# A change to a kernel

A Trainium2 kernel in raw Bass. Each change is traced through the code before it is run; then its result is given, and at the end why.

## The inputs

From the reference program:

~~~python
D_MODEL = 1024
BATCH = 1
SEQ = 256
DEPTH = 2
DEC_BATCH = 1
DEC_SEQ = 512
PAST_LEN = 128
GRID_W = 64
HEAD_DIM = 64
BRANCH_WIDTH = 256
N_BRANCHES = 4
NA_HEADS = 4
NA_KH_MAX = 8
NA_KW = 16
NA_QBLK_W = 16
NA_KBLK_W = NA_QBLK_W + NA_KW
ML_HEADS = 4
ML_CHUNK = 64
ML_N_GATES = 4
CONV_WIDTH = 31
ATT_Q_HEADS = 4
ATT_KV_HEADS = 2
ATT_GROUP = ATT_Q_HEADS // ATT_KV_HEADS
ATT_QBLK = 128
ROPE_THETA = 10000.0
ROPE_AXIS_DIM = HEAD_DIM // 2
MOE_GROUPS = 4
MOE_EXPERTS_PER_GROUP = 4
MOE_N_EXPERTS = MOE_GROUPS * MOE_EXPERTS_PER_GROUP
MOE_TOP_K = 2
MOE_D_EXPERT = 256
NORM_EPS = 1e-6
NEG_INF = -1e30
F32 = jnp.float32
NA_COLS = 3 * NA_HEADS * HEAD_DIM
ML_COLS = 4 * ML_HEADS * HEAD_DIM + ML_N_GATES * ML_HEADS
CONV_COLS = 2 * BRANCH_WIDTH
ATT_COLS = (ATT_Q_HEADS + 2 * ATT_KV_HEADS) * HEAD_DIM
IN_COLS = NA_COLS + ML_COLS + CONV_COLS + ATT_COLS
kernel_name = 'hybrid_bidir_encoder_na_mlstm_conv_gqa_hmoe'
~~~

The reference program's inputs, by name, type and shape:

~~~text
x_prompt: float32 [1, 256, 1024]
x_sample: float32 [1, 512, 1024]
norm_mix_g: float32 [2, 1024]
w_in: float32 [2, 1024, 2832]
na_rpb: float32 [2, 4, 15, 31]
ml_gate_b: float32 [2, 4, 4]
ml_norm_g: float32 [2, 256]
conv_dw_w: float32 [2, 31, 256]
conv_dw_b: float32 [2, 256]
conv_norm_g: float32 [2, 256]
conv_norm_b: float32 [2, 256]
att_q_norm_g: float32 [2, 64]
att_k_norm_g: float32 [2, 64]
w_branch: float32 [2, 4, 256, 1024]
w_gate: float32 [2, 1024, 4096]
b_gate: float32 [2, 4096]
w_out: float32 [2, 1024, 1024]
norm_ffn_g: float32 [2, 1024]
moe_w_group: float32 [2, 1024, 4]
moe_b_group: float32 [2, 4]
moe_w_expert: float32 [2, 1024, 4, 4]
moe_b_expert: float32 [2, 4, 4]
moe_w1: float32 [2, 16, 1024, 256]
moe_w3: float32 [2, 16, 1024, 256]
moe_w2: float32 [2, 16, 256, 1024]
final_norm_g: float32 [1024]
~~~

## The kernel

This version passes the check below. Parts that the changes do not touch are left out, as marked.

~~~python
from contextlib import ExitStack
import numpy as np
import concourse.bass as bass
from concourse import mybir
F32 = mybir.dt.float32
ALU = mybir.AluOpType
ACT = mybir.ActivationFunctionType
AX = mybir.AxisListType
P = 128
D = 1024
KD = D // P
L = 2
GROUPS = [(0, 2), (2, 4)]
T = sum(n for _, n in GROUPS)
TOK = T * P
HALF = TOK // 2
GRID = 64
HD = 64
BW = 256
HEADS = 4
TAPS = 31
PAD = TAPS // 2
NBR = 4
# ... lines 24 to 29 stand in the diff
MIX_CHUNKS = 14
CW = KD * 512
EW = KD * 2 * DE + 2 * D
SEGS = [(0, 256, 0), (256, 512, 256 + PAD)]
CONV_OUT = TOK + PAD
CONV_IN = TOK + 3 * PAD
ATT_UNITS = T * HEADS
PP_GMIX, PP_GFFN, PP_CW, PP_CB, PP_GB, PP_BG = 0, 8, 16, 78, 80, 81
# ... lines 38 to 45 stand in the diff
    def __call__(self, ins, sem=None):
        sem = self.chain if sem is None else sem
        ins.then_inc(sem, 1)
        self.n[sem.num] = self.n.get(sem.num, 0) + 1
        self.eng.wait_ge(sem, self.n[sem.num])
# ... lines 51 to 53 left out
CHUNK_NAMES = ["cv", "at", "gate0", "gate1", "gate2", "ml", "mo", "na", "nv", "gate3", "gate4", "gate5", "gate6",
# ... lines 55 to 58 left out
def schedule():
    steps, count, at = [], {}, {}
    def add(kind, *key):
        i = count.get(kind, 0)
        count[kind] = i + 1
# ... lines 64 to 112 left out
            gate()
            add("ml", g, h)
    add("mnorm")
# ... lines 116 to 122 stand in the diff
        units_of[kind] = i + 1
    last_proj = {}
    for kind, i, key in steps:
        if kind == "proj":
            last_proj[chunk_of(*key)] = i
    tt, ts_, stt = nc.vector.tensor_tensor, nc.vector.tensor_scalar, nc.vector.scalar_tensor_tensor
    reduce_, scan, activate = nc.vector.tensor_reduce, nc.vector.tensor_tensor_scan, nc.scalar.activation
    ctx = ExitStack()
    with ctx:
        def sb(name, shape):
            return ctx.enter_context(nc.sbuf_tensor(name, shape, F32))
        def once(name):
            return ctx.enter_context(nc.semaphore(name))
        layer_sems = []
        def sem(name):
            s = ctx.enter_context(nc.semaphore(name))
            layer_sems.append(s.num)
            return s
        x = sb("x", [P, T, D])
        hT = sb("hT", [P, KD, TOK])
        ring = sb("ring", [P, 2, CW])
        wide = sb("wide", [P, CW])
        reg_a = sb("reg_a", [P, 4608])
# ... lines 146 to 148 left out
        consts = sb("consts", [P, C_N])
        rows = sb("rows", [P, R_N])
        pp = sb("pp", [P, PP_N])
        prob = sb("prob", [P, 2, 512])
        probT = sb("probT", [P, 2, 512])
        outb = sb("outb", [P, 2, BW])
        am_rows = sb("am_rows", [P, TOK])
        dg = sb("dg", [P, 512])
        ones = sb("ones", [P, 4])
# ... lines 158 to 169 stand in the diff
        naqk = reg_a[:, 0:4 * TOK].rearrange("p (j t) -> p j t", j=4)
        nav = reg_a[:, 3072:4608].rearrange("p (t c) -> p t c", t=T)
        hm = reg_a[:, 0:1536].rearrange("p (t c) -> p t c", t=T)
# ... lines 173 to 177 left out
        mT = reg_b[:, 0:KD * TOK].rearrange("p (k t) -> p k t", k=KD)
        rope_tmp = oT[:, 0:3, :].rearrange("p a (b c) -> p (a b) c", c=384)
        cvt = oT[:, 0:2, :].rearrange("p a (b c) -> p (a b) c", c=BW)
# ... lines 181 to 187 stand in the diff
        am = small[:, 200:248].rearrange("p (t d h) -> p t d h", t=T, d=2)
        em = small[:, 248:296].rearrange("p (t d h) -> p t d h", t=T, d=2)
        den = small[:, 296:304].rearrange("p (d t) -> p d t", d=2)
        den2 = small[:, 304:312].rearrange("p (d t) -> p d t", d=2)
# ... lines 192 to 199 stand in the diff
        expert_in = [sem("expert_in0"), sem("expert_in1")]
        proj_mm, turn_mm, score_mm, pt_mm, pv_mm = (sem("proj_mm"), sem("turn_mm"), sem("score_mm"), sem("pt_mm"),
                                                    sem("pv_mm"))
        decay_mm, mlpv_mm = sem("decay_mm"), sem("mlpv_mm")
        a_mix, proj_ev, turn_ev, exp_done, pt_ev = (sem("a_mix"), sem("proj_ev"), sem("turn_ev"), sem("exp_done"),
                                                    sem("pt_ev"))
        gate_out = [sem("gate_out0"), sem("gate_out1")]
        ctanh_done, lsig_ln, decay_done = sem("ctanh_done"), sem("lsig_ln"), sem("decay_done")
        v_mix, glu_done, rope_done, conv_done, cz_done, cn_done = (
            sem("v_mix"), sem("glu_done"), sem("rope_done"), sem("conv_done"), sem("cz_done"), sem("cn_done"))
        max_done, head_done, score_free, bias_done = sem("max_done"), sem("head_done"), sem("score_free"), sem("bias_done")
        lsig_min, rows_done, masked, mlh_done, mn_done = (sem("lsig_min"), sem("rows_done"), sem("masked"),
                                                          sem("mlh_done"), sem("mn_done"))
        mix_var, mix_rs = sem("mix_var"), sem("mix_rs")
# ... lines 214 to 224 stand in the diff
                sp.dma_start(consts[:, :], consts_in).then_inc(inputs_in, 16)
                sp.dma_start(x[:, 0:2, :], x_prompt.rearrange("b (t p) d -> p (b t) d", p=P)).then_inc(inputs_in, 16)
                sp.dma_start(x[:, 2:6, :], x_sample.rearrange("b (t p) d -> p (b t) d", p=P)).then_inc(inputs_in, 16)
# ... lines 228 to 233 stand in the diff
                pool.wait_ge(setup_done, 3)
# ... lines 235 to 241 stand in the diff
                @block.sync
                def _(sp):
                    read_params(sp)
                    if turned is None:
                        for t in range(T):
                            sp.wait_ge(h_done, t + 1)
                            y, r = (y_prompt, t) if t < 2 else (y_sample, t - 2)
                            sp.dma_start(y[0, r * P:(r + 1) * P, :], hb[:, t % 2, :]).then_inc(stored[t % 2], 16)
                        for s in range(2):
                            sp.wait_ge(stored[s], 16 * (T // 2))
                @block.scalar
                def _(act):
                    done = Tally(act, a_chain)
                    for t in range(T):
                        done(activate(squares, x[:, t, :], ACT.Square, accum_out=msq[:, t:t + 1]),
                             sq_done if t == T - 1 else a_chain)
                @block.gpsimd
                def _(pool):
                    pool.wait_ge(var_done, 1)
                    nc.gpsimd.tensor_tensor(rstd[:, 0:T], msq[:, 8:8 + T], nhalf[:, 0:T], ALU.pow).then_inc(rs_done, 1)
                @block.vector
                def _(dve):
# ... lines 264 to 277 stand in the diff
                    scale(0)
                    for t in range(T):
                        if t + 1 < T:
# ... lines 281 to 286 stand in the diff
                               ALU.mult).then_inc(ht_ev, 1)
                if turned is None:
                    return
                @block.tensor
                def _(pe):
                    for t in range(T):
                        pe.wait_ge(h_done, t + 1)
                        for q in range(2):
                            if t >= 2:
# ... lines 296 to 302 stand in the diff
                         ).then_inc(chunk_in[c % 2], 16)
        def wait_chunk(pe, c):
            pe.wait_ge(chunk_in[c % 2], 16 * (c // 2 + 1))
# ... lines 306 to 311 left out
        def mix_tensor(pe):
            def proj(i, name, u):
# ... lines 314 to 318 left out
                for k in range(KD):
                    st = dict(start=(k == 0), stop=(k == KD - 1))
                    if name in ("cv", "na", "ml", "mg", "gate"):
                        j, hf = (u // 2 % 4, u % 2) if name != "mg" else (2, u)
                        mm = nc.tensor.matmul(bank[i % 2][:, 0:HALF], w[:, k, j * P:(j + 1) * P],
                                              hT[:, k, hf * HALF:(hf + 1) * HALF], **st)
                    else:
                        n = BW if name == "mo" else 512
                        mm = nc.tensor.matmul(bank[i % 2][:, 0:n], hT[:, k, u * P:(u + 1) * P], w[:, k, 0:n], **st)
# ... lines 328 to 425 left out
        def mix_scalar(act):
# ... lines 427 to 463 left out
            def exp(i, name, tile, h):
                S = GROUPS[tile_group(tile)][1] * P
# ... lines 466 to 472 left out
            def ptrans(i, name, tile, h):
                S = GROUPS[tile_group(tile)][1] * P
# ... lines 475 to 501 left out
            def decay(i, g, h, d):
                first, n = GROUPS[g]
                S = n * P
# ... lines 505 to 527 left out
        def mix_vector(dve):
# ... lines 529 to 563 left out
            def score(i, name, tile, h):
                S = GROUPS[tile_group(tile)][1] * P
# ... lines 566 to 581 left out
                if h == 0 and (name, tile) not in (("at", 0), ("at", 1)):
                    prev = (name, tile - 2) if tile >= 2 else ("at", tile + 4)
# ... lines 584 to 626 left out
            def decay(i, g, h, d):
                n = GROUPS[g][1]
                S = n * P
# ... lines 630 to 635 left out
            def ml(i, g, h):
                nonlocal s_next
                first, n = GROUPS[g]
                S = n * P
# ... lines 640 to 681 left out
                def _(sp):
                    for c in range(MIX_CHUNKS):
                        if c >= 2:
                            sp.wait_ge(proj_mm, last_proj[c - 2] + 1)
                        load_chunk(sp, layer, c)
                        if c == 1:
                            sp.dma_start(wide[:, :], bias_in[bass.ds(layer, 1)].rearrange("a p n -> (a p) n")
                                         ).then_inc(bias_in_sem, 16)
                @block.gpsimd
                def _(pool):
                    for r, n in enumerate([36, T, 24]):
                        pool.wait_ge(mix_var, r + 1)
                        nc.gpsimd.tensor_tensor(rstd[:, 0:n], msq[:, 0:n], nhalf[:, 0:n], ALU.pow).then_inc(mix_rs, 1)
# ... lines 695 to 697 left out
        def merge(layer):
# ... lines 699 to 702 left out
            with nc.Block() as block:
                @block.sync
                def _(sp):
                    for c in range(2):
                        sp.dma_start((wide[:, :], reg_a[:, 0:CW])[c], wb[bass.ds(layer * 2 + c, 1)]
                                     .rearrange("a p n -> (a p) n")).then_inc(wb_in[c], 16)
                    for s in range(2):
                        sp.wait_ge(gate_out[s], 16 * GATE_UNITS // 4)
                    for m in range(KD):
                        if m >= 2:
                            sp.wait_ge(gated, 8 * (m - 1))
                        sp.dma_start(ring[:, m % 2, 0:NBR * TOK].rearrange("p (n t) -> p n t", n=NBR),
                                     gate_dram[NBR * m:NBR * (m + 1)].rearrange("n p t -> p n t")
                                     ).then_inc(gates_back[m % 2], 16)
                    sp.dma_start(wr_sb[:, :, :].rearrange("p k n -> p (k n)"),
                                 wr[bass.ds(layer, 1)].rearrange("a p n -> (a p) n")).then_inc(wr_in, 16)
                    for c in range(MIX_CHUNKS, CHUNKS):
                        sp.wait_ge(gated, 8 * (KD - 1 + c - MIX_CHUNKS))
                        load_chunk(sp, layer, c)
                @block.tensor
                def _(pe):
                    for q, (m, n, hf) in enumerate(units):
# ... lines 725 to 727 left out
                        for k in range(2):
                            mm = nc.tensor.matmul(bank[q % 8][:, 0:HALF],
# ... lines 730 to 733 left out
                    for o in range(2 * T):
# ... lines 735 to 739 left out
                        for k in range(KD):
                            mm = nc.tensor.matmul(bank[o % 4][:, :], mT[:, k, t * P:(t + 1) * P], w[:, k, :],
                                                  start=(k == 0), stop=(k == KD - 1))
                        mm.then_inc(out_mm, 1)
# ... lines 744 to 749 stand in the diff
                        gate = ring[:, m % 2, n * TOK + hf * HALF:n * TOK + (hf + 1) * HALF]
                        to, tmp = mT[:, m, half[hf]], dg[:, 0:HALF]
                        done(stt(tmp if n else to, gate, 1.0, bank[q % 8][:, 0:HALF], ALU.add, ALU.mult), gated)
                        if n:
                            done(tt(to, to, tmp, ALU.add), merged if n == NBR - 1 else None)
                    for o in range(2 * T):
                        c, t = o // T, o % T
                        dve.wait_ge(out_mm, o + 1)
# ... lines 758 to 787 stand in the diff
                    pe.wait_ge(wr_in, 16)
                    for t in range(T):
                        for k in range(KD):
# ... lines 791 to 857 stand in the diff
                    done(reduce_(ein, prod.rearrange("p t g j -> p t j g"), AX.X, ALU.add))
                    done(reduce_(top1, ein, AX.X, ALU.max))
                    first_of(ein, top1, first1)
# ... lines 861 to 894 stand in the diff
                sp.dma_start(rows[:, :], rows_in[bass.ds(layer, 1), :].to_broadcast([P, R_N])).then_inc(params_in, 16)
# ... lines 896 to 901 stand in the diff
            return read
        with nc.Fori(0, L) as layer:
            normalised("norm1", read_layer_params(layer), PP_GMIX, sem)
            mix(layer)
            merge(layer)
            normalised("norm2", read_first_experts(layer), PP_GFFN, sem)
            experts(layer)
            first, last = min(layer_sems), max(layer_sems)
            assert last - first + 1 == len(layer_sems)
# ... lines 911 to 914 left out
def constants():
    c = np.zeros((P, C_N), np.float32)
    c[:, C_ID:C_ID + P] = np.eye(P)
    p = np.arange(P)
    inv = np.float32(10000.0) ** (-np.arange(0, HD // 2, 2, dtype=np.float32) / np.float32(HD // 2))
    for tile in range(T):
        tok = (tile - GROUPS[tile_group(tile)][0]) * P + p
        pos = np.stack([tok // GRID, tok % GRID], -1).astype(np.float32)
        ang = (pos[:, :, None] * inv.astype(np.float32)).astype(np.float32)
        cos, sin = np.cos(ang), np.sin(ang)
        c[:, C_COS + HD * tile:C_COS + HD * (tile + 1)] = np.concatenate([cos, cos], -1).reshape(P, HD)
        c[:, C_SIN + HD * tile:C_SIN + HD * (tile + 1)] = np.concatenate([-sin, sin], -1).reshape(P, HD)
    q, k = (p % GRID)[:, None], np.arange(GRID)[None]
    start = np.clip(q - 8, 0, GRID - 16)
    c[:, C_WIN:C_WIN + GRID] = np.where((k >= start) & (k < start + 16), 0.0, NEG)
# ... lines 930 to 936 stand in the diff
    w = a["w_in"]
    na, ml, gt, cv, at = 0, 768, 768 + 1024, 768 + 1040, 768 + 1040 + 512
    last = np.zeros((L, D, 512), w.dtype)
# ... lines 940 to 951 left out
    wd = np.stack([kp(chunks[name]) for name in CHUNK_NAMES], 1).reshape(L * CHUNKS, P, CW)
    wb = a["w_branch"].reshape(L, NBR, 2, P, 2, 512).transpose(0, 4, 3, 1, 2, 5).reshape(L * 2, P, CW)
    w13 = np.concatenate([a["moe_w1"], a["moe_w3"]], 3).reshape(L * NE, D, 2 * DE)
    w2 = a["moe_w2"].reshape(L * NE, 2, P, D).transpose(0, 2, 1, 3).reshape(L * NE, P, 2 * D)
    we = np.concatenate([kp(w13), w2], 2)
    wr = kp(np.concatenate([a["moe_w_group"], a["moe_w_expert"].reshape(L, D, NE)], 2))
    turned = lambda v, n: v.reshape(L, n, P).transpose(0, 2, 1)
# ... lines 959 to 968 left out
    side = np.arange(2)[:, None]
    r = np.clip(np.arange(16)[None] - side, 0, 14)
# ... lines 971 to 977 stand in the diff
    nc = bacc.Bacc("TRN2", target_bir_lowering=False, num_devices=1)
    arrays, args = {}, []
    for name, a in laid_out({k: np.asarray(v) for k, v in inputs.items()}).items():
        a = np.ascontiguousarray(a)
# ... lines 982 to 987 stand in the diff
    program(nc, *args)
    r = run_bass_kernel_spmd(nc, [arrays], core_ids=[0])
    return tuple(r.results[0][name] for name in outs)
~~~

## The check

Each version is built for the chip and then run in the instruction-level simulator with its race detector on. The run must end, and the outputs must be finite and agree with the reference within bounds. A version can fail by a data race, a semaphore race, a deadlock, NaN or inf, wrong values, a read of memory that it has not written, or a refusal by the build. The simulator fills memory that was never written with NaN and refuses most reads of bytes that still belong to an earlier tile.

## Change 1, to the kernel above

~~~diff
--- before.py
+++ after.py
@@ -24,6 +24,10 @@
 NG = 4
 NE = 16
 DE = 256
+TOP = 2
+SPARE = 12
+assert TOP * TOK // (P + 1) <= SPARE
+BLOCKS = NE + SPARE
 EPS = 1e-6
 NEG = -1e30
 CHUNKS = 16
@@ -38,8 +42,8 @@
 PP_N = 113
 R_ATT, R_ML, R_CG, R_CB, R_MOE = 0, 384, 640, 896, 1152
 R_N = 1172
-C_ID, C_COS, C_SIN, C_WIN, C_TRI, C_IOTA = 0, 128, 512, 896, 960, 1216
-C_N = 1220
+C_ID, C_COS, C_SIN, C_WIN, C_TRI, C_IOTA, C_E128, C_BEFORE = 0, 128, 512, 896, 960, 1216, 1228, 1244
+C_N = 1372
 class Tally:
     def __init__(self, eng, chain):
         self.eng, self.chain, self.n = eng, chain, {}
@@ -116,7 +120,7 @@
     turns("ml")
     assert next(gates_left, None) is None
     return steps, at
-def program(nc, x_prompt, x_sample, wd, wb, we, wr, pp_in, rows_in, fin_in, bias_in, consts_in, gate_dram, y_prompt, y_sample):
+def program(nc, x_prompt, x_sample, wd, wb, we, wr, pp_in, rows_in, fin_in, bias_in, ffn_in, consts_in, gate_dram, blocks, y_prompt, y_sample):
     steps, at = schedule()
     units_of = {}
     for kind, i, key in steps:
@@ -158,12 +162,16 @@
         gbuf = sb("gbuf", [P, 2, TOK])
         wr_sb = sb("wr_sb", [P, KD, NG + NE])
         small = sb("small", [P, 1024])
+        slots = ctx.enter_context(nc.sbuf_tensor("slots", [P, T * TOP], mybir.dt.uint32))
+        table = ctx.enter_context(nc.sbuf_tensor("table", [P, SPARE + 1], mybir.dt.int32))
         ident = consts[:, C_ID:C_ID + P]
         cos = consts[:, C_COS:C_COS + 384].rearrange("p (t d) -> p t d", t=T)
         sin = consts[:, C_SIN:C_SIN + 384].rearrange("p (t d) -> p t d", t=T)
         win = consts[:, C_WIN:C_WIN + GRID]
         tri = consts[:, C_TRI:C_TRI + 256].rearrange("p (d t) -> p d t", d=2)
-        iota4 = consts[:, C_IOTA:C_IOTA + 4]
+        iota = consts[:, C_IOTA:C_IOTA + SPARE]
+        e128 = consts[:, C_E128:C_E128 + NE]
+        before = consts[:, C_BEFORE:C_BEFORE + P]
         cvag = reg_a[:, 0:4 * TOK].rearrange("p (j t) -> p j t", j=4)
         cvy = reg_a[:, 0:2 * CONV_OUT].rearrange("p (j t) -> p j t", j=2)
         cvz = reg_a[:, 3072:4608].rearrange("p (t c) -> p t c", t=T)
@@ -181,7 +189,7 @@
         top_rows, sum_rows = oT[:, 2, :], oT[:, 3, :]
         bias_tab = wide[:, :].rearrange("p (h r c) -> p h r c", h=HEADS, r=16)
         mlw = wide[:, :].rearrange("p (d j t) -> p d j t", d=2, j=4)
-        tanh_buf = [prob[:, 0, 0:HALF], prob[:, 1, 0:HALF], probT[:, 0, 0:HALF], probT[:, 1, 0:HALF]]
+        h_rows = ring[:, :, :].rearrange("p a b -> p (a b)")[:, 0:T * D].rearrange("p (t d) -> p t d", t=T)
         slot_w = [oT[:, :, :].rearrange("p a b -> p (a b)")[:, 0:EW], reg_b[:, 0:EW]]
         msq, rstd, nhalf = small[:, 0:64], small[:, 64:128], small[:, 128:192]
         negm, rsum, rrec = small[:, 192:194], small[:, 194:196], small[:, 196:197]
@@ -192,8 +200,9 @@
         lmean = small[:, 312:318]
         bg_half = small[:, 320:352]
         rt = small[:, 352:1024]
-        comb = small[:, 928:1024].rearrange("p (t e) -> p t e", t=T)
         bank = [ctx.enter_context(nc.psum_tensor(f"bank{i}", [P, 512], F32)) for i in range(8)]
+        rows_init = once("rows_init")
+        scattered, gathered = once("scattered"), [once(f"gathered{t}") for t in range(T)]
         inputs_in, setup_done, stored = once("inputs_in"), once("setup_done"), [once("stored0"), once("stored1")]
         chunk_in = [sem("chunk_in0"), sem("chunk_in1")]
         params_in, bias_in_sem, wb_in, wr_in = sem("params_in"), sem("bias_in"), [sem("wb_in0"), sem("wb_in1")], sem("wr_in")
@@ -214,11 +223,15 @@
         v_merge, bgh_done, branch_mm = sem("v_merge"), sem("bgh_done"), sem("branch_mm")
         gates_back = [sem("gates_back0"), sem("gates_back1")]
         gated, merged, out_mm, out_ev = sem("gated"), sem("merged"), sem("out_mm"), sem("out_ev")
-        v_route, route_mm, route_diff, route_exp, comb_done = (
-            sem("v_route"), sem("route_mm"), sem("route_diff"), sem("route_exp"), sem("comb_done"))
-        v_exp, up_mm, th_done, hid_done, hid_mm, hid_ev = (sem("v_exp"), sem("up_mm"), sem("th_done"), sem("hid_done"),
-                                                           sem("hid_mm"), sem("hid_ev"))
-        down_mm, y_ev = sem("down_mm"), sem("y_ev")
+        v_route, route_mm, route_diff, route_exp, assigned = (
+            sem("v_route"), sem("route_mm"), sem("route_diff"), sem("route_exp"), sem("assigned"))
+        rank_mm, slots_done, table_done, ffn_row_in = sem("rank_mm"), sem("slots_done"), sem("table_done"), sem("ffn_row")
+        block_in = [sem("block_in0"), sem("block_in1")]
+        xt_mm, xt_ev, up_mm, th_done = sem("xt_mm"), sem("xt_ev"), sem("up_mm"), sem("th_done")
+        v_exp, hid_done, hid_mm, hid_ev = sem("v_exp"), sem("hid_done"), sem("hid_mm"), sem("hid_ev")
+        down_mm, y_ev, y_out = sem("down_mm"), sem("y_ev"), [sem("y_out0"), sem("y_out1")]
+        results_out = sem("results_out")
+        y_free = sem("y_free")
         with nc.Block() as block:
             @block.sync
             def _(sp):
@@ -228,6 +241,9 @@
                 sp.wait_ge(inputs_in, 48)
             @block.gpsimd
             def _(pool):
+                pool.wait_ge(inputs_in, 48)
+                for b in range(BLOCKS):
+                    pool.dma_start(blocks[b * P:(b + 1) * P, :], x[:, b % T, :]).then_inc(rows_init, 16)
                 pool.memset(nhalf, -0.5).then_inc(setup_done, 1)
                 pool.memset(ones[:, :], 1.0).then_inc(setup_done, 1)
                 pool.memset(cvx[:, :, :], 0.0).then_inc(setup_done, 1)
@@ -235,7 +251,9 @@
         def normalised(name, read_params, turned, register):
             a_chain, sq_done, var_done, rs_done, h_done, ht_mm, ht_ev = (
                 register(f"{name}_{s}") for s in ("chain", "sq", "var", "rs", "h", "ht_mm", "ht_ev"))
-            hb = reg_a[:, 0:2 * D].rearrange("p (s d) -> p s d", s=2)
+            rows_kept = turned == PP_GFFN
+            hb = h_rows if rows_kept else reg_a[:, 0:2 * D].rearrange("p (s d) -> p s d", s=2)
+            nb = T if rows_kept else 2
             squares = reg_a[:, 2 * D:3 * D]
             gain_row = reg_a[:, 3 * D:4 * D]
             with nc.Block() as block:
@@ -264,14 +282,19 @@
                     dve.wait_ge(sq_done, 1)
                     ts_(msq[:, 8:8 + T], msq[:, 0:T], 1.0 / D, EPS, ALU.mult, ALU.add).then_inc(var_done, 1)
                     dve.wait_ge(rs_done, 1)
-                    dve.wait_ge(params_in if turned is not None else inputs_in, 32 if turned is not None else 64)
+                    if turned is None:
+                        dve.wait_ge(inputs_in, 64)
+                    elif rows_kept:
+                        dve.wait_ge(ffn_row_in, 16)
+                    else:
+                        dve.wait_ge(params_in, 32)
                     def scale(t):
-                        if t >= 2 and turned is not None:
+                        if t >= nb and turned is not None:
                             dve.wait_ge(ht_mm, 2 * (t - 1))
                         if t >= 2 and turned is None:
                             dve.wait_ge(stored[t % 2], 16 * (t // 2))
-                        if turned is None:
-                            stt(hb[:, t % 2, :], x[:, t, :], rstd[:, t:t + 1], gain_row, ALU.mult,
+                        if turned is None or rows_kept:
+                            stt(hb[:, t % nb, :], x[:, t, :], rstd[:, t:t + 1], gain_row, ALU.mult,
                                 ALU.mult).then_inc(h_done, 1)
                         else:
                             ts_(hb[:, t % 2, :], x[:, t, :], rstd[:, t:t + 1], None, ALU.mult).then_inc(h_done, 1)
@@ -281,6 +304,11 @@
                             scale(t + 1)
                         for q in range(2 if turned is not None else 0):
                             dve.wait_ge(ht_mm, 2 * t + q + 1)
+                            if rows_kept:
+                                nc.vector.tensor_copy(hT[:, 4 * q:4 * q + 4, t * P:(t + 1) * P],
+                                                      bank[(2 * t + q) % 4][:, :].rearrange("p (k c) -> p k c", k=4)
+                                                      ).then_inc(ht_ev, 1)
+                                continue
                             tt(hT[:, 4 * q:4 * q + 4, t * P:(t + 1) * P],
                                bank[(2 * t + q) % 4][:, :].rearrange("p (k c) -> p k c", k=4),
                                pp[:, turned + 4 * q:turned + 4 * q + 4].unsqueeze(2).to_broadcast([P, 4, P]),
@@ -296,7 +324,7 @@
                                 pe.wait_ge(ht_ev, 2 * t + q - 3)
                             for k in range(4):
                                 mm = nc.tensor.transpose(bank[(2 * t + q) % 4][:, k * P:(k + 1) * P],
-                                                         hb[:, t % 2, (4 * q + k) * P:(4 * q + k + 1) * P], ident)
+                                                         hb[:, t % nb, (4 * q + k) * P:(4 * q + k + 1) * P], ident)
                             mm.then_inc(ht_mm, 1)
         def load_chunk(sp, layer, c):
             sp.dma_start(ring[:, c % 2, :], wd[bass.ds(layer * CHUNKS + c, 1)].rearrange("a p n -> (a p) n")
@@ -744,6 +772,7 @@
                 @block.vector
                 def _(dve):
                     done = Tally(dve, v_merge)
+                    dve.wait_ge(rows_init, 16 * BLOCKS)
                     for q, (m, n, hf) in enumerate(units):
                         dve.wait_ge(gates_back[m % 2], 16 * (m // 2 + 1))
                         dve.wait_ge(branch_mm, q + 1)
@@ -758,30 +787,59 @@
                         xs = x[:, t, c * 512:(c + 1) * 512]
                         done(stt(xs, bank[o % 4][:, :], 0.5, xs, ALU.mult, ALU.add), out_ev)
         def experts(layer):
-            def wexp(s):
-                w13 = slot_w[s][:, 0:KD * 2 * DE].rearrange("p (k n) -> p k n", k=KD)
-                w2 = slot_w[s][:, KD * 2 * DE:EW].rearrange("p (k n) -> p k n", k=2)
-                return w13, w2
+            flat = hT[:, :, :].rearrange("p a b -> p (a b)")
+            x_in = [flat[:, s * D:(s + 1) * D] for s in range(2)]
+            xT = [flat[:, (2 + s) * D:(3 + s) * D].rearrange("p (k c) -> p k c", k=KD) for s in range(2)]
+            y_sb = [flat[:, (4 + s) * D:(5 + s) * D] for s in range(2)]
+            up_w = [slot_w[s][:, 0:KD * 2 * DE].rearrange("p (k n) -> p k n", k=KD) for s in range(2)]
+            down_w = [slot_w[s][:, KD * 2 * DE:EW].rearrange("p (k n) -> p k n", k=2) for s in range(2)]
+            hidb = [prob[:, s, 0:DE] for s in range(2)]
+            thb = [prob[:, s, DE:2 * DE] for s in range(2)]
+            hidT = [probT[:, s, 0:DE].rearrange("p (k c) -> p k c", k=2) for s in range(2)]
+            ring_flat = ring[:, :, :].rearrange("p a b -> p (a b)")
+            def y_back(t, c):
+                i = TOP * t + c
+                return ring_flat[:, i * D:(i + 1) * D] if i < 8 else wide[:, (i - 8) * D:(i - 7) * D]
             lg = rt[:, 0:120].rearrange("p (t e) -> p t e", t=T)
             g6 = lambda a: a.unsqueeze(2).to_broadcast([P, T, NG])
             col = lambda o: rt[:, o:o + T]
             four = lambda o: rt[:, o:o + 24].rearrange("p (t g) -> p t g", t=T)
             gl, el = lg[:, :, 0:NG], lg[:, :, NG:NG + NE]
             gmax, gsum, top1, top2, w1, w2, ex = (col(120 + 6 * i) for i in range(7))
-            dexp = rt[:, 168:198].rearrange("p (t c) -> p t c", t=T)
-            group1, first1, first2, ein, masked_e, cand, c4 = (four(200 + 24 * i) for i in range(7))
-            prod = rt[:, 400:496].rearrange("p (t g j) -> p t g j", t=T, g=NG)
-            nbody = 2 * T
-            hidb = [prob[:, 0, 0:DE], prob[:, 1, 0:DE]]
-            thb = [prob[:, 0, DE:2 * DE], prob[:, 1, DE:2 * DE]]
-            hidT = [probT[:, i, 0:DE].rearrange("p (k c) -> p k c", k=2) for i in range(2)]
+            group_exp, group1, first1, first2, ein, masked_e, cand = (four(168 + 24 * i) for i in range(7))
+            prod = rt[:, 336:432].rearrange("p (t g j) -> p t g j", t=T, g=NG)
+            part = lambda o, n: reg_a[:, o:o + n]
+            by_e = lambda a: a.rearrange("p (t e) -> p t e", t=T)
+            one1, one2, both, where, over = (part(96 * i, 96) for i in range(5))
+            rank, count = part(480, 96), part(576, NE)
+            spare, spare_sum, jump = part(592, NE), part(608, NE), part(624, NE)
+            slot_f = part(640, T * TOP).rearrange("p (t c) -> p t c", c=TOP)
+            below = part(656, SPARE * NE).rearrange("p (j e) -> p j e", j=SPARE)
+            table_f, more = part(848, SPARE + 1), part(864, SPARE // 2)
             with nc.Block() as block:
                 @block.sync
                 def _(sp):
-                    with sp.Fori(1, NE // 2) as e2:
-                        for s in range(2):
-                            sp.wait_ge(down_mm, e2 * nbody + s * T - T)
-                            sp.dma_start(slot_w[s], we[bass.ds(layer * NE + e2 * 2 + s, 1)]
+                    sp.wait_ge(table_done, 1)
+                    pairs = sp.value_load(table[0:1, SPARE:SPARE + 1], min_val=NE // 2 + 1, max_val=BLOCKS // 2)
+                    sp.wait_ge(scattered, layer * (16 * T * TOP) + 16 * T * TOP)
+                    def rows_of(pair, s):
+                        sp.dma_start(x_in[s], blocks.rearrange("(b p) d -> b p d", p=P)[bass.ds(pair * 2 + s, 1)]
+                                     .rearrange("a p d -> (a p) d")).then_inc(block_in[s], 16)
+                    for s in range(2):
+                        sp.dma_start(x_in[s], blocks[s * P:(s + 1) * P, :]).then_inc(block_in[s], 16)
+                    with sp.Fori(1, NE // 2) as pair:
+                        for s in range(2):
+                            sp.wait_ge(down_mm, pair * 2 + s - 1)
+                            rows_of(pair, s)
+                            sp.dma_start(slot_w[s], we[bass.ds(layer * NE + pair * 2 + s, 1)]
+                                         .rearrange("a p n -> (a p) n")).then_inc(expert_in[s], 16)
+                    with sp.Fori(NE // 2, pairs) as pair:
+                        for s in range(2):
+                            e = sp.value_load(table[0:1, bass.ds((pair - NE // 2) * 2 + s, 1)], min_val=0,
+                                              max_val=NE - 1)
+                            sp.wait_ge(down_mm, pair * 2 + s - 1)
+                            rows_of(pair, s)
+                            sp.dma_start(slot_w[s], we[bass.ds(layer * NE + e, 1)]
                                          .rearrange("a p n -> (a p) n")).then_inc(expert_in[s], 16)
                 @block.tensor
                 def _(pe):
@@ -791,67 +849,117 @@
                             mm = nc.tensor.matmul(bank[0][:, t * 20:(t + 1) * 20], hT[:, k, t * P:(t + 1) * P],
                                                   wr_sb[:, k, :], start=(k == 0), stop=(k == KD - 1))
                     mm.then_inc(route_mm, 1)
-                    pe.wait_ge(comb_done, 1)
-                    def up(e2, v):
-                        s, t = v // T, v % T
-                        if t == 0:
-                            pe.wait_ge(expert_in[s], 16 * e2 + 16)
-                        pe.wait_ge(hid_done, e2 * nbody + v + 1)
-                        for k in range(KD):
-                            mm = nc.tensor.matmul(bank[v % 2][:, :], hT[:, k, t * P:(t + 1) * P], wexp(s)[0][:, k, :],
-                                                  start=(k == 0), stop=(k == KD - 1))
-                        mm.then_inc(up_mm, 1)
-                    def down(e2, v):
-                        s = v // T
-                        pe.wait_ge(hid_done, e2 * nbody + v + 3)
-                        pe.wait_ge(hid_ev, e2 * nbody + v + 1)
-                        for k in range(2):
-                            mm = nc.tensor.transpose(bank[2 + v % 2][:, k * P:(k + 1) * P],
-                                                     hidb[v % 2][:, k * P:(k + 1) * P], ident)
-                        mm.then_inc(hid_mm, 1)
-                        pe.wait_ge(hid_ev, e2 * nbody + v + 3)
-                        pe.wait_ge(y_ev, e2 * nbody + v + 1)
-                        for c in range(2):
+                    pe.wait_ge(assigned, 1)
+                    every = ones[:, 0:1].to_broadcast([P, P])
+                    for t in range(T + 1):
+                        o = bank[1][:, NE * t:NE * (t + 1)]
+                        for u in range(t):
+                            mm = nc.tensor.matmul(o, every, both[:, NE * u:NE * (u + 1)], start=(u == 0),
+                                                  stop=(t == T and u == T - 1))
+                        if t < T:
+                            mm = nc.tensor.matmul(o, before, both[:, NE * t:NE * (t + 1)], start=(t == 0), stop=True)
+                    mm.then_inc(rank_mm, 1)
+                    pe.wait_ge(table_done, 1)
+                    pairs = pe.value_load(table[0:1, SPARE:SPARE + 1], min_val=NE // 2 + 1, max_val=BLOCKS // 2)
+                    with pe.Fori(0, pairs) as pair:
+                        b = lambda s, more: pair * 2 + (s + more)
+                        for s in range(2):
+                            pe.wait_ge(block_in[s], pair * 16 + 16)
+                            pe.wait_ge(y_ev, b(s, 1))
+                            for k in range(KD):
+                                mm = nc.tensor.transpose(bank[2 + 2 * s + k // 4][:, (k % 4) * P:(k % 4 + 1) * P],
+                                                         x_in[s][:, k * P:(k + 1) * P], ident)
+                            mm.then_inc(xt_mm, 1)
+                        for s in range(2):
+                            pe.wait_ge(expert_in[s], pair * 16 + 16)
+                            pe.wait_ge(xt_ev, b(s, 1))
+                            pe.wait_ge(hid_done, b(s, 1))
+                            for k in range(KD):
+                                mm = nc.tensor.matmul(bank[s][:, :], xT[s][:, k, :], up_w[s][:, k, :],
+                                                      start=(k == 0), stop=(k == KD - 1))
+                            mm.then_inc(up_mm, 1)
+                        for s in range(2):
+                            pe.wait_ge(hid_done, b(s, 3))
+                            pe.wait_ge(hid_ev, b(s, 1))
                             for k in range(2):
-                                mm = nc.tensor.matmul(bank[4 + 2 * (v % 2) + c][:, :], hidT[v % 2][:, k, :],
-                                                      wexp(s)[1][:, k, c * 512:(c + 1) * 512],
-                                                      start=(k == 0), stop=(k == 1))
-                        mm.then_inc(down_mm, 1)
-                    with pe.Fori(0, NE // 2) as e2:
-                        up(e2, 0)
-                        for v in range(nbody):
-                            if v + 1 < nbody:
-                                up(e2, v + 1)
-                            down(e2, v)
+                                mm = nc.tensor.transpose(bank[6 + s][:, k * P:(k + 1) * P],
+                                                         hidb[s][:, k * P:(k + 1) * P], ident)
+                            mm.then_inc(hid_mm, 1)
+                            pe.wait_ge(hid_ev, b(s, 3))
+                            for c in range(2):
+                                for k in range(2):
+                                    mm = nc.tensor.matmul(bank[2 + 2 * s + c][:, :], hidT[s][:, k, :],
+                                                          down_w[s][:, k, c * 512:(c + 1) * 512],
+                                                          start=(k == 0), stop=(k == 1))
+                            mm.then_inc(down_mm, 1)
                 @block.scalar
                 def _(act):
                     act.wait_ge(route_diff, 1)
-                    activate(dexp[:, :, 0:NG], dexp[:, :, 0:NG], ACT.Exp).then_inc(route_exp, 1)
+                    activate(group_exp, group_exp, ACT.Exp).then_inc(route_exp, 1)
                     act.wait_ge(route_diff, 2)
                     activate(ex, ex, ACT.Exp).then_inc(route_exp, 1)
                     act.sem_inc(hid_ev, 2)
-                    with act.Fori(0, NE // 2) as e2:
-                        for v in range(nbody):
-                            act.wait_ge(up_mm, e2 * nbody + v + 1)
-                            act.wait_ge(hid_done, e2 * nbody + v + 1)
-                            activate(thb[v % 2], bank[v % 2][:, 0:DE], ACT.Tanh, scale=0.5).then_inc(th_done, 1)
-                            act.wait_ge(hid_mm, e2 * nbody + v + 1)
-                            activate(hidT[v % 2], bank[2 + v % 2][:, 0:DE].rearrange("p (k c) -> p k c", k=2),
+                    act.wait_ge(table_done, 1)
+                    pairs = act.value_load(table[0:1, SPARE:SPARE + 1], min_val=NE // 2 + 1, max_val=BLOCKS // 2)
+                    with act.Fori(0, pairs) as pair:
+                        b = lambda s, more: pair * 2 + (s + more)
+                        for s in range(2):
+                            act.wait_ge(xt_mm, b(s, 1))
+                            activate(xT[s][:, 0:4, :], bank[2 + 2 * s][:, :].rearrange("p (k c) -> p k c", k=4), ACT.Copy)
+                            activate(xT[s][:, 4:8, :], bank[3 + 2 * s][:, :].rearrange("p (k c) -> p k c", k=4),
+                                     ACT.Copy).then_inc(xt_ev, 1)
+                        for s in range(2):
+                            act.wait_ge(up_mm, b(s, 1))
+                            act.wait_ge(hid_done, b(s, 1))
+                            activate(thb[s], bank[s][:, 0:DE], ACT.Tanh, scale=0.5).then_inc(th_done, 1)
+                        for s in range(2):
+                            act.wait_ge(hid_mm, b(s, 1))
+                            activate(hidT[s], bank[6 + s][:, 0:DE].rearrange("p (k c) -> p k c", k=2),
                                      ACT.Copy).then_inc(hid_ev, 1)
+                        for s in range(2):
+                            act.wait_ge(y_ev, b(s, 3))
+                            act.dma_start(blocks.rearrange("(b p) d -> b p d", p=P)[bass.ds(pair * 2 + s, 1)]
+                                          .rearrange("a p d -> (a p) d"), y_sb[s]).then_inc(y_out[s], 16)
+                @block.gpsimd
+                def _(pool):
+                    pool.wait_ge(rows_init, 16 * BLOCKS)
+                    pool.wait_ge(slots_done, 1)
+                    for t in range(T):
+                        for c in range(TOP):
+                            i = TOP * t + c
+                            pool.indirect_dma_start(
+                                out=blocks, out_offset=bass.IndirectOffsetOnAxis(ap=slots[:, i:i + 1], axis=0),
+                                in_=h_rows[:, t, :], in_offset=None).then_inc(scattered, 16)
+                    pool.sem_inc(y_free, 2)
+                    pool.wait_ge(table_done, 1)
+                    pairs = pool.value_load(table[0:1, SPARE:SPARE + 1], min_val=NE // 2 + 1, max_val=BLOCKS // 2)
+                    with pool.Fori(0, pairs) as pair:
+                        for s in range(2):
+                            pool.wait_ge(y_out[s], pair * 16 + 16)
+                            pool.sem_inc(y_free, 1)
+                    pool.sem_inc(results_out, 1)
+                    pool.wait_ge(results_out, 1)
+                    for t in range(T):
+                        for c in range(TOP):
+                            i = TOP * t + c
+                            pool.indirect_dma_start(
+                                out=y_back(t, c), out_offset=None, in_=blocks,
+                                in_offset=bass.IndirectOffsetOnAxis(ap=slots[:, i:i + 1], axis=0)
+                            ).then_inc(gathered[t], 16)
                 @block.vector
                 def _(dve):
                     done = Tally(dve, v_route)
                     def first_of(src, best, to):
                         done(tt(cand, src, g6(best), ALU.is_equal))
                         done(ts_(cand, cand, -16.0, 16.0, ALU.mult, ALU.add))
-                        done(tt(cand, cand, iota4.unsqueeze(1).to_broadcast([P, T, NG]), ALU.add))
+                        done(tt(cand, cand, iota[:, 0:NG].unsqueeze(1).to_broadcast([P, T, NG]), ALU.add))
                         done(reduce_(ex, cand, AX.X, ALU.min))
                         done(tt(to, cand, g6(ex), ALU.is_equal))
                     dve.wait_ge(route_mm, 1)
                     done(tt(lg, bank[0][:, 0:120].rearrange("p (t e) -> p t e", t=T),
                             rows[:, R_MOE:R_MOE + 20].unsqueeze(1).to_broadcast([P, T, 20]), ALU.add))
                     done(reduce_(gmax, gl, AX.X, ALU.max))
-                    done(tt(dexp[:, :, 0:NG], gl, g6(gmax), ALU.subtract), route_diff)
+                    done(tt(group_exp, gl, g6(gmax), ALU.subtract), route_diff)
                     first_of(gl, gmax, group1)
                     by_group = group1.unsqueeze(3).to_broadcast([P, T, NG, 4])
                     done(tt(prod, el.rearrange("p t (g j) -> p t g j", g=NG), by_group, ALU.mult))
@@ -861,34 +969,65 @@
                     done(stt(masked_e, first1, NEG, ein, ALU.mult, ALU.add))
                     done(reduce_(top2, masked_e, AX.X, ALU.max))
                     first_of(masked_e, top2, first2)
+                    for one, first in ((one1, first1), (one2, first2)):
+                        done(tt(one.rearrange("p (t g j) -> p t g j", t=T, g=NG), by_group,
+                                first.unsqueeze(2).to_broadcast([P, T, NG, 4]), ALU.mult))
+                    done(tt(both, one1, one2, ALU.add), assigned)
                     dve.wait_ge(route_exp, 1)
-                    done(reduce_(gsum, dexp[:, :, 0:NG], AX.X, ALU.add))
+                    done(reduce_(gsum, group_exp, AX.X, ALU.add))
                     done(tt(ex, top2, top1, ALU.subtract), route_diff)
                     dve.wait_ge(route_exp, 2)
                     done(ts_(w1, ex, 1.0, 2.0, ALU.add, ALU.mult))
                     done(tt(w1, w1, gsum, ALU.mult))
                     done(nc.vector.reciprocal(w1, w1))
                     done(tt(w2, w1, ex, ALU.mult))
-                    done(tt(first1, first1, g6(w1), ALU.mult))
-                    done(tt(first2, first2, g6(w2), ALU.mult))
-                    done(tt(c4, first1, first2, ALU.add))
-                    done(tt(comb.rearrange("p t (g j) -> p t g j", g=NG), by_group,
-                            c4.unsqueeze(2).to_broadcast([P, T, NG, 4]), ALU.mult), comb_done)
+                    dve.wait_ge(rank_mm, 1)
+                    done(nc.vector.tensor_copy(reg_a[:, 480:592], bank[1][:, 0:112]))
+                    done(ts_(spare, count, float(P), None, ALU.is_gt))
+                    for j in range(2, T):
+                        done(stt(spare, count, float(P * j), spare, ALU.is_gt, ALU.add))
+                    done(scan(spare_sum, ones[:, 0:1].to_broadcast([P, NE]), spare, 0.0, ALU.mult, ALU.add))
+                    done(tt(jump, spare_sum, spare, ALU.subtract))
+                    done(stt(jump, jump, float(P), e128, ALU.mult, ALU.subtract))
+                    done(ts_(jump, jump, float(P * (NE - 1)), None, ALU.add))
+                    per_e = lambda a: a.unsqueeze(1).to_broadcast([P, T, NE])
+                    done(ts_(over, rank, float(P), None, ALU.is_ge))
+                    done(tt(by_e(over), by_e(over), per_e(jump), ALU.mult))
+                    done(tt(where, rank, over, ALU.add))
+                    done(tt(by_e(where), by_e(where), per_e(e128), ALU.add))
+                    for c, one in enumerate((one1, one2)):
+                        done(tt(over, one, where, ALU.mult))
+                        done(reduce_(slot_f[:, :, c], by_e(over), AX.X, ALU.add))
+                    done(nc.vector.tensor_copy(slots[:, :].rearrange("p (t c) -> p t c", c=TOP), slot_f), slots_done)
+                    done(tt(below, spare_sum.unsqueeze(1).to_broadcast([P, SPARE, NE]),
+                            iota.unsqueeze(2).to_broadcast([P, SPARE, NE]), ALU.is_le))
+                    done(reduce_(table_f[:, 0:SPARE], below, AX.X, ALU.add))
+                    done(ts_(table_f[:, 0:SPARE], table_f[:, 0:SPARE], float(NE - 1), None, ALU.min))
+                    done(ts_(more, iota[:, 0:SPARE // 2], 2.0, spare_sum[:, NE - 1:NE], ALU.mult, ALU.is_lt))
+                    done(reduce_(table_f[:, SPARE:SPARE + 1], more, AX.X, ALU.add))
+                    done(ts_(table_f[:, SPARE:SPARE + 1], table_f[:, SPARE:SPARE + 1], 1.0, float(NE // 2), ALU.max,
+                             ALU.add))
+                    done(nc.vector.tensor_copy(table[:, :], table_f), table_done)
                     dve.sem_inc(hid_done, 2)
                     dve.sem_inc(y_ev, 2)
-                    with dve.Fori(0, NE // 2) as e2:
-                        for v in range(nbody):
-                            s, t = v // T, v % T
-                            dve.wait_ge(th_done, e2 * nbody + v + 1)
-                            stt(thb[v % 2], thb[v % 2], 1.0, bank[v % 2][:, 0:DE], ALU.add, ALU.mult).then_inc(v_exp, 1)
-                            dve.wait_ge(v_exp, e2 * nbody + v + 1)
-                            stt(hidb[v % 2], bank[v % 2][:, DE:2 * DE], comb[:, t, bass.ds(e2 * 2 + s, 1)], thb[v % 2],
-                                ALU.mult, ALU.mult).then_inc(hid_done, 1)
-                            dve.wait_ge(down_mm, e2 * nbody + v + 1)
+                    pairs = dve.value_load(table[0:1, SPARE:SPARE + 1], min_val=NE // 2 + 1, max_val=BLOCKS // 2)
+                    with dve.Fori(0, pairs) as pair:
+                        b = lambda s, more: pair * 2 + (s + more)
+                        for s in range(2):
+                            dve.wait_ge(th_done, b(s, 1))
+                            stt(thb[s], thb[s], 1.0, bank[s][:, 0:DE], ALU.add, ALU.mult).then_inc(v_exp, 1)
+                            dve.wait_ge(v_exp, b(s, 1))
+                            tt(hidb[s], bank[s][:, DE:2 * DE], thb[s], ALU.mult).then_inc(hid_done, 1)
+                        for s in range(2):
+                            dve.wait_ge(down_mm, b(s, 1))
+                            dve.wait_ge(y_free, b(s, 1))
                             for c in range(2):
-                                xs = x[:, t, c * 512:(c + 1) * 512]
-                                ins = tt(xs, bank[4 + 2 * (v % 2) + c][:, :], xs, ALU.add)
+                                ins = nc.vector.tensor_copy(y_sb[s][:, c * 512:(c + 1) * 512], bank[2 + 2 * s + c][:, :])
                             ins.then_inc(y_ev, 1)
+                    for t in range(T):
+                        dve.wait_ge(gathered[t], layer * (16 * TOP) + 16 * TOP)
+                        for c, w in enumerate((w1, w2)):
+                            done(stt(x[:, t, :], y_back(t, c), w[:, t:t + 1], x[:, t, :], ALU.mult, ALU.add))
         def read_layer_params(layer):
             def read(sp):
                 sp.dma_start(pp[:, :], pp_in[bass.ds(layer, 1)].rearrange("a p n -> (a p) n")).then_inc(params_in, 16)
@@ -896,6 +1035,8 @@
             return read
         def read_first_experts(layer):
             def read(sp):
+                sp.dma_start(reg_a[:, 3 * D:4 * D], ffn_in[bass.ds(layer, 1), :].to_broadcast([P, D])
+                             ).then_inc(ffn_row_in, 16)
                 for s in range(2):
                     sp.dma_start(slot_w[s], we[bass.ds(layer * NE + s, 1)].rearrange("a p n -> (a p) n")
                                  ).then_inc(expert_in[s], 16)
@@ -930,7 +1071,9 @@
     s, t = p[:, None], p[None]
     c[:, C_TRI:C_TRI + P] = np.where(s > t, -NEG, 0.0)
     c[:, C_TRI + P:C_TRI + 2 * P] = np.where(s < t, -NEG, 0.0)
-    c[:, C_IOTA:C_IOTA + 4] = np.arange(4)
+    c[:, C_IOTA:C_IOTA + SPARE] = np.arange(SPARE)
+    c[:, C_E128:C_E128 + NE] = P * np.arange(NE)
+    c[:, C_BEFORE:C_BEFORE + P] = p[:, None] < p[None]
     return c
 def laid_out(a):
     kp = lambda w: np.moveaxis(w.reshape(w.shape[0], KD, P, -1), 1, 2).reshape(w.shape[0], P, -1)
@@ -971,7 +1114,7 @@
     bias = a["na_rpb"][:, :, r[:, :, None, None], off[None, None]]
     bias = bias.transpose(0, 2, 4, 1, 3, 5).reshape(L, P, CW)
     return dict(x_prompt=a["x_prompt"], x_sample=a["x_sample"], wd=wd, wb=wb, we=we, wr=wr, pp=pp, rows=rows,
-                fin=a["final_norm_g"].reshape(1, D), bias=bias, consts=constants())
+                fin=a["final_norm_g"].reshape(1, D), bias=bias, ffn=a["norm_ffn_g"], consts=constants())
 def kernel(**inputs):
     import concourse.bacc as bacc
     from concourse.bass_utils import run_bass_kernel_spmd
@@ -982,6 +1125,7 @@
         arrays[f"in_{name}"] = a
         args.append(nc.dram_tensor(f"in_{name}", a.shape, mybir.dt.from_np(a.dtype), kind="ExternalInput").ap())
     args.append(nc.dram_tensor("gate_dram", (KD * NBR, P, TOK), F32, kind="Internal").ap())
+    args.append(nc.dram_tensor("blocks", (BLOCKS * P, D), F32, kind="Internal").ap())
     outs = {"y_prompt": (1, 256, D), "y_sample": (1, 512, D)}
     for name, shape in outs.items():
         args.append(nc.dram_tensor(name, shape, F32, kind="ExternalOutput").ap())
~~~

### Trace

1. Hunks in order.
- Constants: TOP, SPARE=12, BLOCKS=28; consts grows to 1372 columns.
- `program` takes `ffn_in` and the DRAM tensor `blocks`.
- SBUF: `slots`, `table`; views `iota`, `e128`, `before`; `tanh_buf` and `comb` go, `h_rows` over `ring` comes.
- Semaphores: `rows_init`, `scattered`, `gathered` (once), a new expert set per layer.
- Setup: 28 Pool DMAs fill `blocks` from `x`.
- `normalised`: norm2 keeps six rows in `h_rows`, gain from `reg_a[:, 3072:4096]`.
- Merge: DVE waits `rows_init`.
- `experts`: dense loop replaced by scatter, block loop with a register bound, gather.
- - Host arrays: `ffn`, the constants; and the Internal DRAM tensor `blocks`.

2. Do the constants fit? Iota 1216..1228, e128 1228..1244, before 1244..1372 = C_N. In `reg_a`: one1 0, one2 96, both 192, where 288, over 384..480, rank 480..576, count 576..592, spare, spare_sum, jump to 640, slot_f to 652, below 656..848, table_f 848..861, more 864..870: disjoint. `rt`: 168+7*24=336, prod to 432, of 672 columns. SBUF growth is about 700 bytes; the total needs left-out lines.

3. Setup. Pool waits `inputs_in` 48, which covers all three loads, before reading `x`. Could `x` change under these DMAs? norm1 and the mix read x in the printed lines; merge writes it after `dve.wait_ge(rows_init, 16 * BLOCKS)` = 448. The scatter also waits 448. Ordered.

4. norm2. `gain_row` is written by the sync DMA and `ffn_row_in` 16 is awaited before `scale`. Squares use 2048..3072, so no overlap. `nb`=6 means no slot of `h_rows` is reused; 6*1024 = 6144 of ring's 8192. Ring's last readers are merge's output matmuls, and `out_mm` was awaited by DVE there. For `turned is None`, `rows_kept` is False and hb stays in `reg_a`. The PSUM copy needs no gain since h already carries it. `tanh_buf` might have a reader in left-out lines; no printed line reads it.

5. Rank matmuls. Does `start` in bank 1 destroy earlier groups? The Trainium skill's PSUM page says first_mm clears bits over the bank, not data. Groups run one after another: t=0 is one matmul with start; t=3 is u=0 (start), u=1, u=2, then `before` without start; t=6 is six ones-matmuls, stop at u=5. No group is open when the next one starts. With before[k,m]=k<m the result is the count of earlier tokens, and columns 96..112 hold totals on every partition. The copy takes 112 columns to 480..592, which is rank plus count.

6. Slot arithmetic. For rank 130 of expert e with first spare f, the wanted row is (16+f)*128+2. The code gives 130 + jump + 128e with jump = 128f - 128e + 1920, that is 128f + 2050. Equal. Spare thresholds 128, then 256..640 for j=2..5, cover a count of 768 (five spares). Total spares n with 128n+m ≤ 1536 and m ≥ 1 gives n ≤ 11, inside 12. Rows are therefore distinct and below 3584, as the skill's rule on unique scatter indices needs. `table` entry j counts experts with spare_sum ≤ j: the owner, or 15 after the clamp. `pairs` = 8 + max(1, ceil(total/2)), from 9 to 14; the highest table index read is (13-8)*2+1 = 11, in bounds. All 13 columns are written before `table_done`.

7. Is hT still needed when x_in, xT and y_sb take it over (6*1024 = 6144)? The sync load follows `table_done` → `rank_mm` → `assigned` → `route_mm`, so the routing matmuls are finished. It also follows `scattered` layer*192+192, all twelve DMAs. In layer 1 that is 384, the full sum.

8. Loop by hand. Preloads: hid_done=2, y_ev=2, hid_ev=2, y_free=2.
Pair 0, s=0: PE waits block_in 16 and y_ev 1, transposes to banks 2,3; ACT fills xT; PE waits expert_in 16 (from norm2), xt_ev 1, hid_done 1 and writes bank 0. Bank 0's logits were read before the DVE preload. Tanh, then DVE brings hid_done to 3; PE waits hid_done b(0,3)=3. s=1 waits 4. Hidden transpose to bank 6, hid_ev 3, down into banks 2,3, after ACT emptied them.
Pair 1: y_ev 3 means (0,0) was copied out; sync waits down_mm 1 before reloading x_in[0] and slot_w[0], down_mm 2 for slot 1.
Pair 5: y_ev 11 for s=0 is 2 plus nine copies, through (4,0). The last possible pair, 13: sync waits 26 and 27, block_in 224.
Each slot's previous user is covered by these counts.

9. Could y_sb be overwritten while the store runs? DVE in pair 1, s=0 waits y_free 3: two preloaded plus one after y_out[0] ≥ 16. The second store on the same semaphore needs that copy, so two increments never overlap. ACT waits y_ev b(s,3), e.g. 3 for the first store: the copy is complete.

10. Cycle of waits? ACT's order is xT both, tanh both, hidT both, stores. PE's is transposes both, up both, hidden/down per s. DVE does hidden both, then copies. PE's wait for hid_ev b(0,3) needs only hid_mm of s=0, which ACT handles before s=1. DVE's y_free in pair p needs ACT's stores of p-1, and ACT has issued them already. Pool only follows y_out. No cycle appears.

11. Stored y versus reads in `blocks`: the store of block n follows its down, its transpose and its load; other blocks are other rows. The gather follows the last y_out of both slots, and scatter sources in ring are finished by the scattered → load → y_out chain, so y_back 0..7 may overwrite h_rows; 8..11 fill wide's 4096, whose last reader was merge. DVE waits gathered[t] at layer*32+32, two full DMAs. Unused rows hold finite values from `rows_init` or earlier results.

12. Legality. GpSimd touches no PSUM and DMAs stay in DRAM/SBUF. The DVE statistics pass through `done` waits. `once` names are all created before the first `sem` or not between them, so the contiguity assert holds on printed lines. Added semaphores number about twenty.

13. Values: w1 = 1/(2(1+ex)gsum) keeps the tanh half, w2 = w1*ex; x gains w1*y1 + w2*y2, linear in hidden, as the old comb was.

14. No fault was found. The riskiest new access is the in-place reuse of `blocks` under register-held indices, closed by `pool.wait_ge(y_out[s], pair * 16 + 16)` and the `scattered` wait. Residual doubt lies with builder support for loop bounds loaded on PE and with left-out readers. The forecast is a pass.

Verdict before the run: it passes the check (chance of passing: 75 in 100).

### Result

The version passed the check.

## Why change 1 passed

A near version failed with a semaphore race:

~~~text
SemaphoreRace: Pool (I-6517) drains, which waits for semaphore $166 scattered to reach 384, the software DGE's count for the DMAs it queued on it, but the semaphore is at 192 after being decremented or cleared without a dma_reset: on hardware Pool is still waiting (dma_reset the semaphore before clearing it).
~~~

From that version to this one:

~~~diff
--- before.py
+++ after.py
@@ -203,4 +203,5 @@
         bank = [ctx.enter_context(nc.psum_tensor(f"bank{i}", [P, 512], F32)) for i in range(8)]
         rows_init = once("rows_init")
+        scattered, gathered = once("scattered"), [once(f"gathered{t}") for t in range(T)]
         inputs_in, setup_done, stored = once("inputs_in"), once("setup_done"), [once("stored0"), once("stored1")]
         chunk_in = [sem("chunk_in0"), sem("chunk_in1")]
@@ -226,5 +227,5 @@
             sem("v_route"), sem("route_mm"), sem("route_diff"), sem("route_exp"), sem("assigned"))
         rank_mm, slots_done, table_done, ffn_row_in = sem("rank_mm"), sem("slots_done"), sem("table_done"), sem("ffn_row")
-        scattered, block_in = sem("scattered"), [sem("block_in0"), sem("block_in1")]
+        block_in = [sem("block_in0"), sem("block_in1")]
         xt_mm, xt_ev, up_mm, th_done = sem("xt_mm"), sem("xt_ev"), sem("up_mm"), sem("th_done")
         v_exp, hid_done, hid_mm, hid_ev = sem("v_exp"), sem("hid_done"), sem("hid_mm"), sem("hid_ev")
@@ -232,5 +233,4 @@
         results_out = sem("results_out")
         y_free = sem("y_free")
-        gathered = [sem(f"gathered{t}") for t in range(T)]
         with nc.Block() as block:
             @block.sync
@@ -820,7 +820,7 @@
                 @block.sync
                 def _(sp):
-                    sp.wait_ge(scattered, 16 * T * TOP)
                     sp.wait_ge(table_done, 1)
                     pairs = sp.value_load(table[0:1, SPARE:SPARE + 1], min_val=NE // 2 + 1, max_val=BLOCKS // 2)
+                    sp.wait_ge(scattered, layer * (16 * T * TOP) + 16 * T * TOP)
                     def rows_of(pair, s):
                         sp.dma_start(x_in[s], blocks.rearrange("(b p) d -> b p d", p=P)[bass.ds(pair * 2 + s, 1)]
@@ -917,4 +917,8 @@
                             activate(hidT[s], bank[6 + s][:, 0:DE].rearrange("p (k c) -> p k c", k=2),
                                      ACT.Copy).then_inc(hid_ev, 1)
+                        for s in range(2):
+                            act.wait_ge(y_ev, b(s, 3))
+                            act.dma_start(blocks.rearrange("(b p) d -> b p d", p=P)[bass.ds(pair * 2 + s, 1)]
+                                          .rearrange("a p d -> (a p) d"), y_sb[s]).then_inc(y_out[s], 16)
                 @block.gpsimd
                 def _(pool):
@@ -931,8 +935,4 @@
                     pairs = pool.value_load(table[0:1, SPARE:SPARE + 1], min_val=NE // 2 + 1, max_val=BLOCKS // 2)
                     with pool.Fori(0, pairs) as pair:
-                        for s in range(2):
-                            pool.wait_ge(y_ev, pair * 2 + (s + 3))
-                            pool.dma_start(blocks.rearrange("(b p) d -> b p d", p=P)[bass.ds(pair * 2 + s, 1)]
-                                           .rearrange("a p d -> (a p) d"), y_sb[s]).then_inc(y_out[s], 16)
                         for s in range(2):
                             pool.wait_ge(y_out[s], pair * 16 + 16)
@@ -1026,5 +1026,5 @@
                             ins.then_inc(y_ev, 1)
                     for t in range(T):
-                        dve.wait_ge(gathered[t], 16 * TOP)
+                        dve.wait_ge(gathered[t], layer * (16 * TOP) + 16 * TOP)
                         for c, w in enumerate((w1, w2)):
                             done(stt(x[:, t, :], y_back(t, c), w[:, t:t + 1], x[:, t, :], ALU.mult, ALU.add))
~~~

The change puts software-DGE DMAs inside a loop over two layers, and that is where it could most easily break. Pool issues 6*2 = 12 scatters per layer, each adding 16, so 192 per layer.

In the near version `scattered` was a `sem(...)`, recorded in `layer_sems`. The printed `first, last = min(layer_sems), max(layer_sems)` suggests that this range is cleared at each layer's end; the clearing lines are left out. The message agrees: the software DGE's count expects 384, two layers' worth, but the semaphore stands at 192 after being decremented or cleared without a dma_reset. That rule comes from the message.

In this version the line is `scattered, gathered = once("scattered"), [once(f"gathered{t}") for t in range(T)]`, so neither enters `layer_sems`. The waits grow instead: `layer * (16 * T * TOP) + 16 * T * TOP` gives 192 then 384, and `gathered` 32 then 64.

`y_out` is still a layer semaphore, but its stores moved to `act.dma_start`, away from Pool's software queue. The message names only `scattered`; that `gathered` and `y_out` would have failed alike is likely, not run.

On a chip. No chip run of this version is shown, and a pass in the simulator leaves that open.

The trace in hindsight. The forecast was right. Steps 7 and 11 came nearest, with "In layer 1 that is 384, the full sum" and the `gathered` wait. No step asked what a per-layer clear does to a semaphore that Pool's DMAs count on; step 12 used `once` only for the contiguity assert. So the central risk was closed in arithmetic, not in reason.

Step 8 is false at "sync waits 26 and 27": `pair * 2 + s - 1` at pair 13 gives 25 and 26. Step 3 is false where it says that the mix reads `x` in the printed lines: no printed line of the mix reads `x`, and `proj` reads `hT`.

Steps 2, 4, 12 and 14 leaned on or deferred to left-out lines. The pass settles step 14's doubt about loaded loop bounds as far as build and simulator go.

To carry over. When Pool DMAs enter a loop whose semaphores are cleared each trip, check that every semaphore they increment either stays outside the clear, with wait values that grow with the trip, or is dma_reset before it is cleared, as the message says.
